# A change to a kernel

A Trainium2 kernel in raw Bass for eight cores. Each change is traced through the code before it is run; then its result is given, and at the end why.

## The inputs

From the reference program:

~~~python
D_MODEL = 1024
BATCH = 8
SEQ = 2048
DEPTH = 1
DEC_BATCH = 128
DEC_SEQ = 4
PAST_LEN = 16384
PAGE_SIZE = 128
D_MIX = D_MODEL
D_POOL = D_MIX // 2
D_CONV = D_MIX - D_POOL
POOL_WINDOWS = (2, 4, 8, 16)
N_POOL_GROUPS = len(POOL_WINDOWS)
POOL_GC = D_POOL // N_POOL_GROUPS
POOL_BUF = max(POOL_WINDOWS) - 1
N_CONV_HEADS = 8
CONV_HEAD_DIM = D_CONV // N_CONV_HEADS
CONV_W = 3
D_FF = 2816
D_IN_PROJ = D_POOL + 3 * D_CONV
RMS_EPS = 1e-6
kernel_name = 'hybrid_pool_shortconv_convffn_step'
def setup_inputs(seed: int = 0) -> dict:
    key = jax.random.key(seed)
    ks = jax.random.split(key, 24)
    f32 = jnp.float32
    nrm = lambda k, s, sc: jax.random.normal(k, s, f32) * sc
    return {
        'x_prompt': nrm(ks[0], (BATCH, SEQ, D_MODEL), 1.0),
        'x_sample': nrm(ks[1], (DEC_BATCH, DEC_SEQ, D_MODEL), 1.0),
        'state_pool': nrm(ks[2], (DEPTH, DEC_BATCH, POOL_BUF, D_POOL), 1.0),
        'state_conv': nrm(ks[3], (DEPTH, DEC_BATCH, CONV_W - 1, D_CONV), 1.0),
        'state_ffn': nrm(ks[4], (DEPTH, DEC_BATCH, CONV_W - 1, 2 * D_FF), 1.0),
        'c_prompt': nrm(ks[5], (BATCH, D_MODEL), 1.0),
        'c_sample': nrm(ks[6], (DEC_BATCH, D_MODEL), 1.0),
        'w_ada': nrm(ks[7], (DEPTH, D_MODEL, 6 * D_MODEL), 0.02),
        'b_ada': nrm(ks[8], (DEPTH, 6 * D_MODEL), 0.02),
        'g_pre_mix': 1.0 + nrm(ks[9], (DEPTH, D_MODEL), 0.05),
        'g_post_mix': 1.0 + nrm(ks[10], (DEPTH, D_MODEL), 0.05),
        'g_pre_ffn': 1.0 + nrm(ks[11], (DEPTH, D_MODEL), 0.05),
        'g_post_ffn': 1.0 + nrm(ks[12], (DEPTH, D_MODEL), 0.05),
        'w_in': nrm(ks[13], (DEPTH, D_MODEL, D_IN_PROJ), D_MODEL ** -0.5),
        'pool_w': nrm(ks[14], (DEPTH, N_POOL_GROUPS, POOL_GC, POOL_GC), POOL_GC ** -0.5),
        'pool_scale': 1.0 + nrm(ks[15], (DEPTH, D_POOL), 0.1),
        'conv_w': nrm(ks[16], (DEPTH, CONV_W, D_CONV), CONV_W ** -0.5),
        'w_out': nrm(ks[17], (DEPTH, D_MIX, D_MODEL), D_MIX ** -0.5),
        'ffn_w_up': nrm(ks[18], (DEPTH, D_MODEL, 2 * D_FF), D_MODEL ** -0.5),
        'ffn_conv_w': nrm(ks[19], (DEPTH, CONV_W, 2 * D_FF), CONV_W ** -0.5),
        'ffn_w_down': nrm(ks[20], (DEPTH, D_FF, D_MODEL), D_FF ** -0.5),
    }
~~~

## The kernel

This version passes the check below. Parts that the changes do not touch are left out, as marked.

~~~python
import numpy as np
from contextlib import ExitStack
import concourse.bass as bass
import concourse.mybir as mybir
from concourse.bass_utils import run_bass_kernel_spmd
F32 = mybir.dt.float32
BF16 = mybir.dt.bfloat16
AF = mybir.ActivationFunctionType
ALU = mybir.AluOpType
NCORES = 8
D = 1024
KC = 8
T = 2048
NS = 16
DS = 4
TS = NS * DS
# ... lines 17 to 21 left out
WIN = (2, 4, 8, 16)
PB = 15
NV = 196
V_GPRE = 0
V_GFFN = 8
V_BADA = 16
V_PSC = 48
# ... lines 29 to 34 left out
class Region:
# ... lines 36 to 40 left out
    def alias(self, olds):
        for o in olds:
            if o.w is not None:
                self.r.append(o.w)
            self.r.extend(o.r)
# ... lines 46 to 50 left out
class Op:
    __slots__ = ("eng", "fn", "deps", "order", "sig", "need", "dma", "sem", "n", "idx", "cost", "nbytes", "start", "fin")
# ... lines 53 to 59 left out
        self.eng = eng
# ... lines 61 to 67 left out
    def activation(self, out=None, in_=None, func=None, bias=None, scale=None, accum_out=None):
        self.us += 0.2 + 0.0008 * _free(in_) + (0.2 if accum_out is not None else 0.0) + (0.1 if scale is not None else 0.0)
# ... lines 70 to 79 left out
    def tensor_scalar(self, out, a, s1, s2, op0, op1=None):
        self._vec(out, 0.17, 0.0006)
# ... lines 82 to 93 left out
class Sched:
# ... lines 95 to 102 left out
        o.eng = eng
# ... lines 104 to 136 left out
    def op(self, eng, fn, reads=(), writes=(), deps=()):
        return self._mk(eng, fn, reads, writes, deps)
    def dma(self, eng, fn, sem, n, reads=(), writes=(), deps=()):
# ... lines 140 to 221 left out
    def emit(self, eng, e):
        waited = {}
        for o in self.ops[eng]:
# ... lines 225 to 229 left out
            for s, v in need.items():
                if waited.get(s, 0) < v:
# ... lines 232 to 247 left out
def mm_group(out_ap, lhs_list, rhs_list):
    def fn(e):
        n = len(lhs_list)
        inst = None
        for i in range(n):
            inst = e.matmul(out_ap, lhs_list[i], rhs_list[i], start=(i == 0), stop=(i == n - 1))
        return inst
    return fn
def mm_part(out_ap, lhs_list, rhs_list, first, last):
    def fn(e):
        n = len(lhs_list)
        inst = None
        for i in range(n):
            inst = e.matmul(out_ap, lhs_list[i], rhs_list[i], start=(first and i == 0), stop=(last and i == n - 1))
        return inst
    return fn
def tr_group(outs, ins, ident):
    def fn(e):
        inst = None
        for o, i in zip(outs, ins):
            inst = e.transpose(o, i, ident)
        return inst
    return fn
def build_program():
# ... lines 272 to 286 left out
    pw_d = din("pool_w", [128, 512])
# ... lines 288 to 300 left out
    arena = es.enter_context(nc.sbuf_tensor("arena", [128, ARENA_BYTES // 2], BF16))
    cur = [0]
    place = {}
    def alloc(shape, dtype):
        esz = 4 if dtype == F32 else 2
        n = 1
        for s in shape[1:]:
            n *= s
        off = cur[0]
        cur[0] += (n * esz + 31) // 32 * 32
        assert cur[0] <= ARENA_BYTES, ("SBUF arena overflow", cur[0])
        ap = arena[:, off // 2: off // 2 + n * esz // 2]
        if dtype == F32:
            ap = ap.bitcast(F32)
        if len(shape) == 3:
            ap = ap.rearrange("p (a b) -> p a b", b=shape[2])
        elif len(shape) == 4:
            ap = ap.rearrange("p (a b c) -> p a b c", b=shape[2], c=shape[3])
        if shape[0] < 128:
            ap = ap[0:shape[0]]
        place[id(ap)] = (off, off + n * esz)
        return ap
    def overlap(lo, hi, olds):
        return [r for ap, regs in olds if place[id(ap)][0] < hi and lo < place[id(ap)][1] for r in regs]
    VECS = alloc([128, NV], F32)
    VD = alloc([128, 16], F32)
    CTS = alloc([128, KC, 18], F32)
    SC = alloc([128, KC, 18], BF16)
    G18 = alloc([18, D], F32)
    G1T = alloc([128, KC, 17], F32)
    S1T = alloc([128, KC, 17], F32)
# ... lines 332 to 335 left out
    INVC = alloc([128, 4, 16], F32)
# ... lines 337 to 352 left out
    h2a_off = cur[0]
    H2A = alloc([128, KC, 1024], BF16)
    end = cur[0]
    cur[0] = h2a_off
    ROWB1 = alloc([128, D], F32)
    ROWG1 = alloc([128, D], F32)
    assert cur[0] <= end
    cur[0] = end
    win_off = cur[0]
    WINP = alloc([128, KC, 512], BF16)
# ... lines 363 to 369 stand in the diff
    TT_ = [alloc([128, VW], F32) for _ in range(2)]
    SBW = NS * (PB + DS)
    TP = [alloc([128, SBW], F32) for _ in range(2)]
    QB = [alloc([128, 514], F32) for _ in range(4)]
    XC = alloc([128, 512], F32)
    ACC = alloc([128, 512], F32)
    VS = alloc([128, 4, NS, PB + DS], F32)
    QS = alloc([128, 4, NS, 2 + DS], F32)
    XCS = alloc([128, TS], F32)
    ACCS = alloc([128, TS], F32)
    XN1 = [alloc([128, D], BF16) for _ in range(4)]
    x_end = max(cur[0], x_off + 4 * 4096 + NPAIR * 2 * (1024 + TS))
# ... lines 382 to 386 left out
    PADA = [alloc([128, KC, 256], BF16) for _ in range(8)]
    assert cur[0] <= y_end
    cur[0] = y_end
    BYS = alloc([128, KC, TS], BF16)
    GT1P = alloc([128, D], F32)
    GT1S = alloc([128, D], F32)
    XN2 = [alloc([128, D], BF16) for _ in range(4)]
    p1_end = cur[0]
    XNS = QB[0].bitcast(BF16)[:, 0:D]
    G2COLS = 1024 + TS
# ... lines 397 to 401 left out
    TSB = [alloc([128, 4, TS], F32) for _ in range(2)]
# ... lines 403 to 421 left out
    PS = es.enter_context(nc.psum_tensor("ps", [128, 8, 512], F32))
    def psb(b):
        return PS[:, b, :].bitcast(BF16)
# ... lines 425 to 427 left out
    K = Sched()
    R = Region
    r_ps = [R("ps%d" % i) for i in range(8)]
# ... lines 431 to 436 left out
    r_tmp = R("tmp")
    r_vecs, r_vd, r_sc, r_idb, r_invc, r_eps = [R(n) for n in
                                                             ("vecs", "vd", "sc", "idb", "invc", "eps")]
    r_g1, r_s1, r_g2, r_s2 = R("g1"), R("s1"), R("g2"), R("s2")
    r_gt1, r_gt = R("gt1"), R("gt")
# ... lines 442 to 450 left out
    def release_xt(i):
        assert i not in xt_free
        xt_free.append(i)
# ... lines 454 to 477 left out
    def dma1(eng, out_ap, in_ap, reads=(), writes=(), sem=None, deps=()):
        return K.dma(eng, lambda e: [e.dma_start(out=out_ap, in_=in_ap)], sem if sem is not None else next_misc(), 1,
                     reads=reads, writes=writes, deps=deps)
    def flat(ap):
        return ap.rearrange("p k n -> p (k n)")
    def ring_load(src):
        i = ring_i[0] % RING_N
        ring_i[0] += 1
        dma1("pool", flat(RING[i]), src, writes=[r_ring[i]], sem=s_ring[i])
        return i
    def tile_rows(t):
        return (t * 128, 128) if t < 16 else (T, TS)
    ST_SS1, ST_RS1, ST_SSM, ST_RSM, ST_SS2, ST_RS2, ST_SSF, ST_RSF = range(8)
    r_stat = [[R("stat%d_%d" % (k, t)) for t in range(17)] for k in range(8)]
    def rms_act(src_ap, rows, k_ss, k_rs, t, src_regs, junk, r_junk):
        K.op("act", lambda e: e.activation(out=junk, in_=src_ap, func=AF.Square, accum_out=STAT[0:rows, k_ss, t:t + 1]),
             reads=src_regs, writes=[r_stat[k_ss][t], r_junk])
        K.op("act", lambda e: e.activation(out=STAT[0:rows, k_rs, t:t + 1], in_=STAT[0:rows, k_ss, t:t + 1],
                                           func=AF.Sqrt, bias=EPSB[0:rows, :], scale=1.0 / D),
# ... lines 497 to 500 left out
    def load_x(t, src_d, reads=(), deps=(), eng="sp"):
        r0, rows = tile_rows(t)
        xi = next_xt()
        dma1(eng, XT[xi][0:rows, :], src_d[r0:r0 + rows, :], reads=reads, writes=[r_xt[xi]], sem=s_xt[xi] if eng == "sp" else None, deps=deps)
        return xi
    dma1("sp", CTS, cT_d.rearrange("(kc p) s -> p kc s", p=128), writes=[r_sc])
    dma1("sp", IDF, ident_d, writes=[r_tmp])
    dma1("sp", VECS, vecs_d, writes=[r_vecs])
    r_poolw = R("poolw")
    r_win = [R("win%d" % i) for i in range(5)]
    r_wout = [R("wout%d" % i) for i in range(2)]
    r_xn1 = [R("xn1_%d" % i) for i in range(4)]
    r_xn2 = [R("xn2_%d" % i) for i in range(4)]
    r_xns = R("xns")
    xload = {}
    def h_load(t, eng="sp"):
        xload[t] = load_x(t, x_d, eng=eng)
    def h_buf(t):
        return (XN2[0], r_xn2[0]) if t == 16 else (XN1[t % 4], r_xn1[t % 4])
    def h_act(t):
        r0, rows = tile_rows(t)
        xi = xload[t]
        xn, r_xn = h_buf(t)
        rms_act(XT[xi][0:rows, :], rows, ST_SS1, ST_RS1, t, [r_xt[xi]], xn[0:rows, :], r_xn)
    def h_dve(t):
        r0, rows = tile_rows(t)
        xi = xload.pop(t)
        xn, r_xn = h_buf(t)
        rms_recip(rows, ST_RS1, t)
        K.op("dve", lambda e: e.tensor_scalar(xn[0:rows, :], XT[xi][0:rows, :], STAT[0:rows, ST_RS1, t:t + 1], None, ALU.mult),
             reads=[r_xt[xi], r_stat[ST_RS1][t]], writes=[r_xn])
        release_xt(xi)
    for t in range(4):
        h_load(t)
    ada = {}
    r_pada = [R("pada%d" % i) for i in range(8)]
    def ada_src(vec, p):
        k = vec * 4 + p
        if vec < 2:
            return wada1_d[k * 128:(k + 1) * 128, :]
        return wada2_d[(k - 8) * 256:(k - 7) * 256, :].rearrange("(a q) n -> q a n", q=128)
    def ada_load(vec, p, deps=()):
        i = ada_i[0] % 2
# ... lines 544 to 560 stand in the diff
        for g, w in enumerate(WIN):
            for t in range(w - 1):
                inst = e.memset(INVC[:, g, t:t + 1], 1.0 / (t + 1))
            inst = e.memset(INVC[:, g, w - 1:16], 1.0 / w)
        return inst
    K.op("dve", _invc, writes=[r_invc])
    K.op("act", lambda e: e.activation(out=SC, in_=CTS, func=AF.Silu), reads=[r_sc], writes=[r_sc])
    K.op("dve", lambda e: e.tensor_copy(IDB, IDF), reads=[r_tmp], writes=[r_idb])
    def _vd(e):
        e.tensor_scalar(VD[:, 0:8], VECS[:, V_BADA + 8:V_BADA + 16], 1.0, None, ALU.add)
# ... lines 571 to 582 stand in the diff
    r_tp = [R("tp%d" % i) for i in range(2)]
    r_xc, r_acc, r_xcs, r_accs = R("xc"), R("acc"), R("xcs"), R("accs")
    r_vs = [R("vs%d" % i) for i in range(4)]
    r_qs = [R("qs%d" % i) for i in range(4)]
    r_rows1, r_rows2 = R("rows1"), R("rows2")
    r_hb = [[R("hb%d_%d" % (i, k)) for k in range(4)] for i in range(2)]
    r_hs = R("hs")
    r_by = [[R("by%d_%d" % (c, k)) for k in range(KC)] for c in range(4)]
    r_bys = [R("bys%d" % k) for k in range(KC)]
    def _z(e):
        inst = None
        for g in range(4):
            inst = e.memset(VB[g][:, 0:16], 0.0)
        for j in range(4):
            inst = e.memset(QB[j][:, 0:2], 0.0)
        for i in range(2):
            inst = e.memset(TP[i], 0.0)
        return inst
    K.op("pool", _z, writes=r_vb + r_qb + r_tp)
# ... lines 602 to 617 stand in the diff
        outs, ins = [], []
        for kk in range(2):
            for tt in range(4):
                outs.append(psb(bank)[:, kk * 512 + tt * 128:kk * 512 + (tt + 1) * 128])
                ins.append(xns[tt][:, (2 * gi + kk) * 128:(2 * gi + kk + 1) * 128])
        K.op("pe", tr_group(outs, ins, IDB), reads=r_xns_ + [r_idb], writes=[r_ps[bank]])
    def h_ev(gi, bank, eng, GT, ST, r_mod, dst, c0, r_dst):
        def f(e):
            inst = None
            for kk in range(2):
                kc = 2 * gi + kk
                o_, i_ = dst[:, kc, c0:c0 + 512], psb(bank)[:, kk * 512:(kk + 1) * 512]
                if eng == "act":
                    inst = e.activation(out=o_, in_=i_, func=AF.Identity, bias=ST[:, kc, 0:1], scale=GT[:, kc, 0:1])
                else:
                    inst = e.tensor_scalar(o_, i_, GT[:, kc, 0:1], ST[:, kc, 0:1], ALU.mult, ALU.add)
            return inst
        K.op(eng, f, reads=[r_ps[bank]] + r_mod, writes=[r_dst])
    def samp_tr_ev(bank, xn, r_xn, GT, ST, r_mod, dst, c0, r_dst):
        K.op("pe", tr_group([psb(bank)[:, kc * 128:kc * 128 + TS] for kc in range(KC)],
                            [xn[0:TS, kc * 128:(kc + 1) * 128] for kc in range(KC)], IDB[0:TS, 0:TS]),
             reads=[r_xn, r_idb], writes=[r_ps[bank]])
        src = psb(bank).rearrange("p (k n) -> p k n", k=KC)[:, :, 0:TS].rearrange("p k (s r) -> p k s r", r=DS)
        o_ = dst[:, :, c0:c0 + TS].rearrange("p k (s r) -> p k s r", r=DS)
        chain(K, "dve", [lambda e: e.tensor_tensor(o_, src, GT[:, :, 1:17].unsqueeze(3).to_broadcast([128, KC, NS, DS]), ALU.mult),
                         lambda e: e.tensor_tensor(o_, o_, ST[:, :, 1:17].unsqueeze(3).to_broadcast([128, KC, NS, DS]), ALU.add)],
              [r_ps[bank]] + r_mod, [r_dst])
    def h_T(c, gi, bank, eng):
        h_tr(gi, bank, XN1, r_xn1)
        h_ev(gi, bank, eng, G1T, S1T, [r_g1, r_s1], HB[c % 2], 0, r_hb[c % 2][gi])
    def ada_piece(vec, p, bank, dst, r_dst, bcol, gcol):
        wt, r_wt = ada.pop((vec, p))
        def f(e):
            inst = None
            for q in range(2):
                for kc in range(KC):
                    inst = e.matmul(PS[:, bank, q * 18:(q + 1) * 18], wt[:, kc, q * 128:(q + 1) * 128], SC[:, kc, :],
                                    start=(kc == 0), stop=(kc == KC - 1))
            return inst
        op = K.op("pe", f, reads=[r_wt, r_sc], writes=[r_ps[bank]])
        src = PS[:, bank, 0:36].rearrange("p (q s) -> p q s", q=2)[:, :, 0:17]
        d = dst[:, 2 * p:2 * p + 2, :]
        b = (VD if gcol is not None else VECS)[:, bcol + 2 * p:bcol + 2 * p + 2].unsqueeze(2).to_broadcast([128, 2, 17])
        fns = [lambda e: e.tensor_tensor(d, src, b, ALU.add)]
        if gcol is not None:
            g_ = VECS[:, gcol + 2 * p:gcol + 2 * p + 2].unsqueeze(2).to_broadcast([128, 2, 17])
            fns.append(lambda e: e.tensor_tensor(d, d, g_, ALU.mult))
        chain(K, "dve", fns, [r_ps[bank], r_vd, r_vecs], [r_dst])
        return op
    def gate_piece(vec, p, bank, rowb, rowg, r_rows, dstP, dstS, r_dst):
        wt, r_wt = ada.pop((vec, p))
        sl = slice(p * 256, (p + 1) * 256)
        K.op("pe", mm_group(PS[0:18, bank, 0:256], [SC[:, kc, :] for kc in range(KC)], [wt[:, kc, :] for kc in range(KC)]),
             reads=[r_wt, r_sc], writes=[r_ps[bank]])
        chain(K, "dve", [lambda e: e.tensor_tensor(G18[:, sl], PS[0:18, bank, 0:256], rowb[0:18, sl], ALU.add),
                         lambda e: e.tensor_tensor(G18[:, sl], G18[:, sl], rowg[0:18, sl], ALU.mult)],
              [r_ps[bank], r_rows], [r_g18])
        if p == 3:
            scr = dout("scr%d" % vec, [18, D])
            r_scr = R("scr%d" % vec)
            out_ops.append(dma1("sp", scr, G18, reads=[r_g18], writes=[r_scr]))
# ... lines 679 to 696 stand in the diff
    def mm_seq(jobs):
        def f(e):
            inst = None
            for (o_, l_, r_, st, sp_) in jobs:
# ... lines 701 to 708 stand in the diff
                 writes=[r_wout[hb]])
# ... lines 710 to 733 stand in the diff
        for lev in range(g + 1, 0, -1):
            sh = 1 << (lev - 1)
            bounds.append((sh, max(cur_lo, sh)))
            cur_lo = max(cur_lo - sh, 0)
        bounds.reverse()
        srcb, rsrc = V, rV
        for n_, (sh, lo_) in enumerate(bounds):
            dstb, rdst = TT_[n_ % 2], r_tt[n_ % 2]
            K.op("dve", lambda e, dstb=dstb, srcb=srcb, lo_=lo_, sh=sh: e.tensor_tensor(
                dstb[:, lo_:528], srcb[:, lo_:528], srcb[:, lo_ - sh:528 - sh], ALU.add), reads=[rsrc], writes=[rdst])
            srcb, rsrc = dstb, rdst
        Sw, rSw = srcb, rsrc
        Dt, rD = BY[c % 3][:, g, :], r_by[c][g]
        fns = [lambda e: e.scalar_tensor_tensor(Dt, Sw[:, 16:528], 1.0 / w, V[:, 16:528], ALU.mult, ALU.subtract)]
        if c == 0:
# ... lines 749 to 757 stand in the diff
            vf = VS[:, g, :, :].rearrange("p s r -> p (s r)")
            ps3 = PS[:, sbank, 0:TS]
            K.op("act", lambda e: e.activation(out=v3[:, :, PB:PB + DS], in_=ps3.rearrange("p (s r) -> p s r", r=DS),
                                               func=AF.Copy), reads=[r_ps[sbank]], writes=[r_vs[g]])
            srcb, rsrc = vf, r_vs[g]
            for n_ in range(g + 1):
                sh = 1 << n_
                lo_ = sh
                dstb, rdst = TP[n_ % 2], r_tp[n_ % 2]
                K.op("dve", lambda e, dstb=dstb, srcb=srcb, lo_=lo_, sh=sh: e.tensor_tensor(
                    dstb[:, lo_:SBW], srcb[:, lo_:SBW], srcb[:, lo_ - sh:SBW - sh], ALU.add), reads=[rsrc], writes=[rdst])
                srcb, rsrc = dstb, rdst
            s3 = srcb.rearrange("p (s r) -> p s r", r=PB + DS)
# ... lines 771 to 777 stand in the diff
        for hb in range(2):
            op = K.op("pe", mm_group(PS[:, b + hb, :], [POOLW[:, g, :]], [WOUT[:, g, hb * 512:(hb + 1) * 512]]),
                      reads=[r_poolw, r_wout[0]], writes=[r_ps[b + hb]])
        K.op("act", lambda e: e.activation(out=WOUT[:, g, :], in_=PS[:, b:b + 2, :].rearrange("p a n -> p (a n)"), func=AF.Copy),
             reads=[r_ps[b], r_ps[b + 1]], writes=[r_wfold[g]])
    def V_item(c, j, samp):
        bx, bc, bb = 2, 3, 4
        sbank = misc_bank() if samp else None
        for n_, bk in enumerate((bx, bc, bb)):
            K.op("pe", mm_seq(proj(c, bk, WINJ[j], 128 * n_, sbank, 64 * n_)),
                 reads=[r_win[1 + j]] + r_hb[c % 2] + ([r_hs] if samp else []),
                 writes=[r_ps[bk]] + ([r_ps[sbank]] if samp else []))
        w0 = VECS[:, V_CW + 0 * 4 + j:V_CW + 0 * 4 + j + 1]
        w1 = VECS[:, V_CW + 1 * 4 + j:V_CW + 1 * 4 + j + 1]
        w2 = VECS[:, V_CW + 2 * 4 + j:V_CW + 2 * 4 + j + 1]
        Q, rQ = QB[j], r_qb[j]
        K.op("act", lambda e: e.activation(out=XC, in_=PS[:, bx, :], func=AF.Copy), reads=[r_ps[bx]], writes=[r_xc])
        K.op("dve", lambda e: e.tensor_tensor(Q[:, 2:514], PS[:, bc, :], XC, ALU.mult), reads=[r_ps[bc], r_xc], writes=[rQ])
        K.op("act", lambda e: e.activation(out=ACC, in_=Q[:, 2:514], func=AF.Copy, scale=w2), reads=[rQ, r_vecs], writes=[r_acc])
        K.op("dve", lambda e: e.scalar_tensor_tensor(ACC, Q[:, 1:513], w1, ACC, ALU.mult, ALU.add), reads=[rQ, r_vecs], writes=[r_acc])
        K.op("dve", lambda e: e.scalar_tensor_tensor(ACC, Q[:, 0:512], w0, ACC, ALU.mult, ALU.add), reads=[rQ, r_vecs], writes=[r_acc])
        K.op("dve", lambda e: e.tensor_tensor(BY[c % 3][:, 4 + j, :], ACC, PS[:, bb, :], ALU.mult),
             reads=[r_acc, r_ps[bb]], writes=[r_by[c][4 + j]])
        if c < 3:
            K.op("act", lambda e: e.activation(out=Q[:, 0:2], in_=Q[:, 512:514], func=AF.Copy), reads=[], writes=[rQ])
        else:
            K.op("pool", lambda e: e.tensor_copy(NPC[:, j, PB:PB + 2], Q[:, 512:514]), reads=[rQ], writes=[r_npc[4 + j]])
        if samp:
            sb = PS[:, sbank, 0:3 * TS]
            q3 = QS[:, j, :, :]
            a3 = ACCS.rearrange("p (s r) -> p s r", r=DS)
            K.op("act", lambda e: e.activation(out=XCS, in_=sb[:, 0:TS], func=AF.Copy), reads=[r_ps[sbank]], writes=[r_xcs])
            K.op("dve", lambda e: e.tensor_tensor(q3[:, :, 2:6], sb[:, TS:2 * TS].rearrange("p (s r) -> p s r", r=DS),
                                                  XCS.rearrange("p (s r) -> p s r", r=DS), ALU.mult),
                 reads=[r_ps[sbank], r_xcs], writes=[r_qs[j]])
            K.op("act", lambda e: e.activation(out=a3, in_=q3[:, :, 2:2 + DS], func=AF.Copy, scale=w2),
                 reads=[r_qs[j], r_vecs], writes=[r_accs])
            chain(K, "dve", [
                lambda e: e.scalar_tensor_tensor(a3, q3[:, :, 1:1 + DS], w1, a3, ALU.mult, ALU.add),
                lambda e: e.scalar_tensor_tensor(a3, q3[:, :, 0:DS], w0, a3, ALU.mult, ALU.add)], [r_qs[j], r_vecs], [r_accs])
            K.op("dve", lambda e: e.tensor_tensor(BYS[:, 4 + j, :], ACCS, sb[:, 2 * TS:3 * TS], ALU.mult),
                 reads=[r_accs, r_ps[sbank]], writes=[r_bys[4 + j]])
# ... lines 820 to 823 left out
    def post_b1(t, b, xi, k_ss, k_rs, GTt, r_gtt, final):
        r0, rows = tile_rows(t)
        psv = PS[0:rows, b:b + 2, :].rearrange("p a n -> p (a n)")
        rms_act(psv, rows, k_ss, k_rs, t, [r_ps[b], r_ps[b + 1]], TMP[0:rows, :], r_tmp)
        rms_recip(rows, k_rs, t)
        K.op("dve", lambda e: e.scalar_tensor_tensor(TMP[0:rows, :], psv, STAT[0:rows, k_rs, t:t + 1], GTt[0:rows, :],
                                                     ALU.mult, ALU.mult),
             reads=[r_ps[b], r_ps[b + 1], r_stat[k_rs][t], r_gtt], writes=[r_tmp])
        K.op("dve",
             lambda e: e.tensor_tensor(XT[xi][0:rows, :], TMP[0:rows, :], XT[xi][0:rows, :], ALU.add),
             reads=[r_tmp], writes=[r_xt[xi]])
        return dma1("sp", y_d[r0:r0 + rows, :], XT[xi][0:rows, :], reads=[r_xt[xi]], writes=[r_yd[t]], sem=s_o_xt[xi])
    def O_mm(t, b):
        r0, rows = tile_rows(t)
        if t == 16:
            lhs = [BYS[:, kc, :] for kc in range(KC)]
            rr = r_bys
        else:
            lhs = [BY[(t // 4) % 3][:, kc, (t % 4) * 128:(t % 4 + 1) * 128] for kc in range(KC)]
            rr = r_by[t // 4]
        for hb in range(2):
            K.op("pe", mm_group(PS[0:rows, b + hb, :], lhs, [WOUT[:, kc, hb * 512:(hb + 1) * 512] for kc in range(KC)]),
                 reads=rr + r_wfold + [r_wout[1]], writes=[r_ps[b + hb]])
        GTt = GT1S if t == 16 else GT1P
        post_b1(t, b, oload[t], ST_SSM, ST_RSM, GTt, r_gt1, False)
    def b2_buf(t):
        return (XNS, r_xns) if t == 16 else (XN2[t % 4], r_xn2[t % 4])
# ... lines 851 to 855 left out
    def b2_dve(t):
        r0, rows = tile_rows(t)
        xi = oload.pop(t)
        xn, r_xn = b2_buf(t)
        rms_recip(rows, ST_RS2, t)
        K.op("dve", lambda e: e.tensor_scalar(xn[0:rows, :], XT[xi][0:rows, :], STAT[0:rows, ST_RS2, t:t + 1], None, ALU.mult),
             reads=[r_xt[xi], r_stat[ST_RS2][t]], writes=[r_xn])
        release_xt(xi)
    r_h2 = [[R("h2_%d_%d" % (c, k)) for k in range(4)] for c in range(4)]
    r_h2s = R("h2s")
    def h2_T(c, gi, bank, eng):
# ... lines 867 to 873 stand in the diff
            h2_T(c, gi, misc_bank(), "act" if gi < 3 else "dve")
    def o_tile(t, b):
        O_load(t)
        O_mm(t, b)
    def b2(t):
        b2_act(t)
        b2_dve(t)
# ... lines 881 to 932 stand in the diff
                    ada_piece(4, k, misc_bank(), G2T, r_g2, 8, V_GFFN)
                else:
                    ada_piece(3, k - 4, misc_bank(), S2T, r_s2, V_BADA + 16, None)
                if k < 6:
                    ada_load(*((4, k + 2) if k < 2 else (3, k - 2)))
        if n == 8:
            for t in (14, 15):
                h_load(t)
    p1x = ([(HB[i], r_hb[i]) for i in range(2)] + [(HS, [r_hs]), (POOLW, [r_poolw])] +
           [(ap, [rr]) for aps, rs in ((VB, r_vb), (TT_, r_tt), (TP, r_tp), (QB, r_qb), (XN1, r_xn1)) for ap, rr in zip(aps, rs)] +
           [(XC, [r_xc]), (ACC, [r_acc]), (XCS, [r_xcs]), (ACCS, [r_accs]), (VS, r_vs), (QS, r_qs)])
    for rr in [r for c in (2, 3) for r in r_h2[c]] + [r_h2s, r_gt]:
        rr.alias(r_win)
    r_xns.alias(r_qb[0:1] + r_qb[1:2])
    gate2 = [lambda p=p: gate_piece(5, p, 6 + p % 2, ROWB2, ROWG2, r_rows2, GTP, GTS, r_gt) for p in range(4)]
    ffn_wi = {}
    def ffn_load(gi, i):
        if i < NPAIR and (gi, i) not in ffn_wi:
            ffn_wi[(gi, i)] = ring_load(wup_d[i * 128:(i + 1) * 128, :])
    def state_out():
        out_ops.append(dma1("sp", nps_d, VS.rearrange("p a b c -> p (a b c)"), reads=r_vs, deps=[last_p]))
        out_ops.append(dma1("sp", ncs_d, QS.rearrange("p a b c -> p (a b c)"), reads=r_qs, deps=[last_p]))
        out_ops.append(dma1("sp", npc_d, flat(NPC), reads=r_npc))
# ... lines 956 to 962 left out
    p1x.append((QB[0], [r_xns]))
    for ap, rr in zip(TB2, r_t2):
        rr.alias(overlap(place[id(ap)][0], place[id(ap)][1], p1x))
    def g_alias(i):
# ... lines 967 to 970 left out
        r_g[i].alias(regs)
        r_gs[i // 2].alias(regs)
    for rr in r_usb + r_tsb:
        rr.alias(r_win)
# ... lines 975 to 980 left out
    p1y = ([(WOUT, r_wout + r_wfold), (BY[0], r_by[0] + r_by[3]), (BY[1], r_by[1]), (BYS, r_bys), (GT1P, [r_gt1]), (GT1S, [r_gt1])] +
           [(ap, [rr]) for ap, rr in zip(XN2, r_xn2)])
    def load_wdn(q):
        lo = place[id(WDN)][0] + q * 4 * D
        r_wdn[q].alias(overlap(lo, lo + 4 * D, p1y))
        dma1("pool", flat(WDN[:, 2 * q:2 * q + 2, :]), wdn_d[:, 2 * q * D:(2 * q + 2) * D], writes=[r_wdn[q]])
    def fw_of(kk, c):
        return VECS[:, V_FW + kk * NCH + c:V_FW + kk * NCH + c + 1]
    def corr_compute():
        w0 = VECS[:, V_FW:V_FW + NCH]
        w1 = VECS[:, V_FW + NCH:V_FW + 2 * NCH]
        tmp = TSB[0].rearrange("p c n -> p (c n)")[:, 0:NCH]
        h0, h1 = HALO[:, :, 0], HALO[:, :, 1]
        K.op("pool", lambda e: e.tensor_tensor(CORR[:, :, 1], h1, w0, ALU.mult), reads=r_halo + [r_vecs], writes=[r_corr])
        K.op("pool", lambda e: e.tensor_tensor(CORR[:, :, 0], h0, w0, ALU.mult), reads=r_halo + [r_vecs], writes=[r_corr])
        K.op("pool", lambda e: e.tensor_tensor(tmp, h1, w1, ALU.mult), reads=r_halo + [r_vecs], writes=[r_tsb[0]])
# ... lines 997 to 1002 left out
    def ffn_group(gi, hook):
        samp = (gi == 1)
        Hx = H2B if samp else H2A
        h2r = [r for c in (2 * gi, 2 * gi + 1) for r in r_h2[c]] + ([r_h2s] if samp else [])
        fix = []
        def chunk(i, ab):
# ... lines 1009 to 1011 left out
            wi = ffn_wi[(gi, i)]
            b0 = next_pair()
            bs = 6 + pb % 2
            psv = PS[:, b0:b0 + 2, :].rearrange("p a n -> p (a n)")
            psx = PS[:, bs, q * TS:(q + 1) * TS]
            jobs = []
            for kc in range(KC):
                l_ = RING[wi][:, kc, ab * 128:(ab + 1) * 128]
                st, sp_ = kc == 0, kc == KC - 1
                if samp:
                    jobs.append((psx, l_, Hx[:, kc, 1024:1024 + TS], st, sp_))
                jobs.append((PS[:, b0, :], l_, Hx[:, kc, 0:512], st, sp_))
                jobs.append((PS[:, b0 + 1, :], l_, Hx[:, kc, 512:1024], st, sp_))
            rp = [r_ps[b0], r_ps[b0 + 1]]
            K.op("pe", mm_seq(jobs), reads=[r_ring[wi]] + h2r, writes=rp + ([r_ps[bs]] if samp else []))
            ti = ab * NT2 + i % NT2
            tv, rT = TB2[ti], r_t2[ti]
            if samp:
# ... lines 1030 to 1032 left out
            def f_t0(e):
                e.activation(out=hdst, in_=psv[:, 1022:1024], func=AF.Copy)
                return e.activation(out=tv, in_=psv, func=AF.Copy, scale=fw_of(2, c))
# ... lines 1036 to 1298 left out
    return tuple(np.ascontiguousarray(a.astype(np.float32)) for a in (y_p, y_s, npp, ncp, nfp, nps, ncs, nfs))
~~~

## The check

Each version is built for the chip and then run in the instruction-level simulator with its race detector on. The run must end, and the outputs must be finite and agree with the reference within bounds. A version can fail by a data race, a semaphore race, a deadlock, NaN or inf, wrong values, a read of memory that it has not written, or a refusal by the build. The simulator fills memory that was never written with NaN and refuses most reads of bytes that still belong to an earlier tile.

## Change 1, to the kernel above

~~~diff
--- before.py
+++ after.py
@@ -363,7 +363,7 @@
     WINJ = [alloc([128, KC, 384], BF16) for _ in range(4)]
     x_off = cur[0]
     HB = [alloc([128, KC, 512], BF16) for _ in range(2)]
-    HS = alloc([128, KC, TS], BF16)
+    HS = alloc([128, KC, TS + 16], BF16)
     POOLW = alloc([128, 4, 128], BF16)
     VW = 528
     VB = [alloc([128, VW], F32) for _ in range(4)]
@@ -544,17 +544,19 @@
         ada_i[0] += 1
         dma1("pool", RING[i].rearrange("p (a k) n -> p a (k n)", k=4), ada_src(vec, p), writes=[r_ring[i]], sem=s_ring[i], deps=deps)
         ada[(vec, p)] = (RING[i], r_ring[i])
-    for v, vec in enumerate((1, 0)):
+    for p in range(4):
+        ada[(1, p)] = (PADA[4 + p], r_pada[4 + p])
+        ada[(0, p)] = (PADA[p], r_pada[p])
+    def pada_load(vec):
         for p in range(4):
-            dma1("pool", flat(PADA[v * 4 + p]), ada_src(vec, p), writes=[r_pada[v * 4 + p]])
-            ada[(vec, p)] = (PADA[v * 4 + p], r_pada[v * 4 + p])
+            ap, rr = ada[(vec, p)]
+            dma1("pool", flat(ap), ada_src(vec, p), writes=[rr])
+    pada_load(1)
     dma1("pool", flat(WINP), winp_d, writes=[r_win[0]])
     PWF = TMP[:, 128:128 + 512]
     r_pwf = R("pwf")
-    dma1("pool", PWF, pw_d, writes=[r_pwf])
     def winj_load(j):
         dma1("pool", flat(WINJ[j]), winj_d[j * 128:(j + 1) * 128, :], writes=[r_win[1 + j]])
-    winj_load(0)
     K.op("dve", lambda e: e.memset(EPSB, EPS), writes=[r_eps])
     def _invc(e):
         inst = None
@@ -571,12 +573,6 @@
         return e.tensor_scalar(VD[:, 8:16], VECS[:, V_BADA + 24:V_BADA + 32], 1.0, None, ALU.add)
     K.op("dve", _vd, reads=[r_vecs], writes=[r_vd])
     r_g18 = R("g18")
-    def _pw(e):
-        inst = None
-        for g in range(4):
-            inst = e.tensor_scalar(POOLW[:, g, :], PWF[:, g * 128:(g + 1) * 128], VECS[:, V_PSC + g:V_PSC + g + 1], None, ALU.mult)
-        return inst
-    K.op("dve", _pw, reads=[r_pwf, r_tmp, r_vecs], writes=[r_poolw])
     r_vb = [R("vb%d" % i) for i in range(4)]
     r_qb = [R("qb%d" % i) for i in range(4)]
     r_tt = [R("tt%d" % i) for i in range(2)]
@@ -602,16 +598,13 @@
     for t in range(4):
         h_act(t)
         h_dve(t)
-    h_load(16)
-    h_act(16)
-    h_dve(16)
-    winj_load(1)
-    h_load(4, "pool")
-    h_load(5, "pool")
-    winj_load(2)
-    h_load(6, "pool")
-    h_load(7, "pool")
-    winj_load(3)
+    for t in range(4, 8):
+        h_load(t, "pool")
+    pada_load(0)
+    winj_load(0)
+    dma1("pool", PWF, pw_d, writes=[r_pwf])
+    for j in range(1, 4):
+        winj_load(j)
     dma1("pool", VS.rearrange("p a b c -> p (a b c)"), stp_d, writes=r_vs)
     dma1("pool", QS.rearrange("p a b c -> p (a b c)"), stc_d, writes=r_qs)
     def h_tr(gi, bank, xns, r_xns_):
@@ -679,18 +672,20 @@
             K.dma("sp", lambda e: [e.dma_start(out=dstP, in_=scr[0:1, :].to_broadcast([128, D]))] +
                   [e.dma_start(out=dstS[r:TS:DS, :], in_=scr[1:1 + NS, :]) for r in range(DS)], next_misc(), 1 + DS,
                   reads=[r_scr], writes=[r_dst])
-    start_banks = [6, 7, 0, 1]
-    for gi in range(4):
-        h_tr(gi, start_banks[gi], XN1, r_xn1)
-    for p in range(4):
-        ada_piece(1, p, 4 + p % 2, G1T, r_g1, 0, V_GPRE)
-    for p in range(4):
-        ada_piece(0, p, 4 + p % 2, S1T, r_s1, V_BADA, None)
-    for gi in range(4):
-        h_ev(gi, start_banks[gi], ("act", "dve")[gi % 2], G1T, S1T, [r_g1, r_s1], HB[0], 0, r_hb[0][gi])
-    samp_tr_ev(2, XN2[0], r_xn2[0], G1T, S1T, [r_g1, r_s1], HS, 0, r_hs)
+    def h_ev0(gi, bank, eng, dst, r_dst):
+        def f(e):
+            inst = None
+            for kk in range(2):
+                kc = 2 * gi + kk
+                o_, i_ = dst[:, kc, 0:512], psb(bank)[:, kk * 512:(kk + 1) * 512]
+                if eng == "act":
+                    inst = e.activation(out=o_, in_=i_, func=AF.Copy, scale=G1T[:, kc, 0:1])
+                else:
+                    inst = e.tensor_scalar(o_, i_, G1T[:, kc, 0:1], None, ALU.mult)
+            return inst
+        K.op(eng, f, reads=[r_ps[bank], r_g1], writes=[r_dst])
     misc_b = [0]
-    misc_set = [[6, 7, 1]]
+    misc_set = [[6, 7, 0, 1]]
     def misc_bank():
         misc_b[0] += 1
         return misc_set[0][misc_b[0] % len(misc_set[0])]
@@ -701,8 +696,10 @@
                 inst = e.matmul(o_, l_, r_, start=st, stop=sp_)
             return inst
         return f
-    for rr in r_wout + [r for c in range(2) for r in r_by[c]]:
-        rr.alias(r_pada)
+    for rr in r_wout:
+        rr.alias(r_pada[0:4])
+    for rr in [r for c in range(2) for r in r_by[c]]:
+        rr.alias(r_pada[4:8])
     def wout_load():
         for hb in range(2):
             dma1("pool", WOUT[:, 4 * hb:4 * hb + 4, :], wout_d[4 * hb * 128:(4 * hb + 4) * 128, :].rearrange("(k q) n -> q k n", q=128),
@@ -710,24 +707,34 @@
         K.dma("pool", lambda e: [e.dma_start(out=ROWB1[0:18, :], in_=rows_d[0:1, :].to_broadcast([18, D])),
                                  e.dma_start(out=ROWG1[0:18, :], in_=rows_d[1:2, :].to_broadcast([18, D]))], next_misc(), 2,
               writes=[r_rows1])
-    def proj(c, bank, wt, col0, sbank, scol):
+    def proj(c, bank, wt, col0, sbank, scol, ns=TS):
         jobs = []
         for kc in range(KC):
             w = wt[:, kc, col0:col0 + 128]
             jobs.append((PS[:, bank, :], w, HB[c % 2][:, kc, :], kc == 0, kc == KC - 1))
             if sbank is not None:
-                jobs.append((PS[:, sbank, scol:scol + TS], w, HS[:, kc, :], kc == 0, kc == KC - 1))
+                jobs.append((PS[:, sbank, scol:scol + ns], w, HS[:, kc, 0:ns], kc == 0, kc == KC - 1))
         return jobs
     p_n = [0]
     def P_item(c, g, samp):
+        op, sbank = P_mm(c, g, samp)
+        P_win(c, g, samp, sbank)
+        return op
+    def P_mm(c, g, samp):
         w = WIN[g]
         p_n[0] += 1
-        BP = 0 if p_n[0] <= 6 and p_n[0] % 2 == 0 else 5
+        BP = 2 if p_n[0] <= 8 and p_n[0] % 2 == 0 else 5
         sbank = misc_bank() if samp else None
-        op = K.op("pe", mm_seq(proj(c, BP, WINP, g * 128, sbank, 0)), reads=[r_win[0]] + r_hb[c % 2] + ([r_hs] if samp else []),
+        op = K.op("pe", mm_seq(proj(c, BP, WINP, g * 128, sbank, 0, TS + 16)), reads=[r_win[0]] + r_hb[c % 2] + ([r_hs] if samp else []),
                   writes=[r_ps[BP]] + ([r_ps[sbank]] if samp else []))
         V, rV = VB[g], r_vb[g]
+        if samp:
+            K.op("act", lambda e: e.activation(out=V[:, 0:16], in_=PS[:, sbank, TS:TS + 16], func=AF.Copy), reads=[r_ps[sbank]], writes=[rV])
         K.op("act", lambda e: e.activation(out=V[:, 16:528], in_=PS[:, BP, :], func=AF.Copy), reads=[r_ps[BP]], writes=[rV])
+        return op, sbank
+    def P_win(c, g, samp, sbank):
+        w = WIN[g]
+        V, rV = VB[g], r_vb[g]
         bounds = []
         cur_lo = 16
         scur = 0
@@ -749,9 +756,9 @@
             fns.append(lambda e: e.tensor_tensor(Sw[:, 16:32], Sw[:, 16:32], INVC[:, g, :], ALU.mult))
             fns.append(lambda e: e.tensor_tensor(Dt[:, 0:16], Sw[:, 16:32], V[:, 16:32], ALU.subtract))
         chain(K, "dve", fns, [rSw, rV, r_invc], [rD, rSw])
-        if c < 3:
+        if c in (0, 2):
             K.op("act", lambda e: e.activation(out=V[:, 1:16], in_=V[:, 513:528], func=AF.Copy), reads=[], writes=[rV])
-        else:
+        elif c == 3:
             K.op("pool", lambda e: e.tensor_copy(NPC[:, g, 0:PB], V[:, 513:528]), reads=[rV], writes=[r_npc[g]])
         if samp:
             v3 = VS[:, g, :, :]
@@ -771,7 +778,6 @@
             K.op("dve", lambda e: e.scalar_tensor_tensor(BYS[:, g, :].rearrange("p (s r) -> p s r", r=DS), s3[:, :, PB:PB + DS],
                                                          1.0 / w, v3[:, :, PB:PB + DS], ALU.mult, ALU.subtract),
                  reads=[rsrc, r_vs[g]], writes=[r_bys[g]])
-        return op
     r_wfold = [R("wfold%d" % g) for g in range(4)]
     def wfold(g):
         b = 0 if g % 2 == 0 else 6
@@ -867,7 +873,6 @@
         h_tr(gi, bank, XN2, r_xn2)
         dst, c0 = (H2A if c < 2 else H2B), (c % 2) * 512
         h_ev(gi, bank, eng, G2T, S2T, [r_g2, r_s2], dst, c0, r_h2[c][gi])
-    gate1 = [lambda p=p: gate_piece(2, p, p % 2, ROWB1, ROWG1, r_rows1, GT1P, GT1S, r_gt1) for p in range(4)]
     H2Areg = [r_h2[c][k] for c in range(2) for k in range(4)]
     def h2_all(c):
         for gi in range(4):
@@ -881,52 +886,92 @@
     later = {}
     def at(n, f):
         later.setdefault(n, []).append(f)
+    raw_banks = [6, 7, 0, 1]
+    for gi in range(4):
+        h_tr(gi, raw_banks[gi], XN1, r_xn1)
+    for p in range(4):
+        ada_piece(1, p, 4 + p % 2, G1T, r_g1, 0, V_GPRE)
+    for gi in range(4):
+        h_ev0(gi, raw_banks[gi], ("act", "dve")[gi % 2], HB[0], r_hb[0][gi])
+    for g in range(4):
+        P_mm(0, g, False)
+    for t in range(4, 8):
+        h_act(t)
+        h_dve(t)
+    for gi in range(4):
+        h_tr(gi, 3 + gi % 2, XN1, r_xn1)
+        h_ev0(gi, 3 + gi % 2, "act", HB[1], r_hb[1][gi])
+    h_load(16)
+    h_act(16)
+    h_dve(16)
+    for p in range(4):
+        ada_piece(0, p, 3 + p % 2, S1T, r_s1, V_BADA, None)
+    for g in range(4):
+        P_win(0, g, False, None)
+        P_mm(1, g, False)
+    for gi in range(4):
+        h_ev(gi, raw_banks[gi], ("act", "dve")[gi % 2], G1T, S1T, [r_g1, r_s1], HB[0], 0, r_hb[0][gi])
+    for gi in range(4):
+        h_T(1, gi, misc_bank(), ("act", "dve")[gi % 2])
+    samp_tr_ev(misc_bank(), XN2[0], r_xn2[0], G1T, S1T, [r_g1, r_s1], HS, 0, r_hs)
+    K.op("act", lambda e: e.activation(out=HS[:, :, TS:TS + 16], in_=HB[1][:, :, 496:512], func=AF.Copy), reads=r_hb[1], writes=[r_hs])
+    def _pw(e):
+        inst = None
+        for g in range(4):
+            inst = e.tensor_scalar(POOLW[:, g, :], PWF[:, g * 128:(g + 1) * 128], VECS[:, V_PSC + g:V_PSC + g + 1], None, ALU.mult)
+        return inst
+    K.op("dve", _pw, reads=[r_pwf, r_tmp, r_vecs], writes=[r_poolw])
+    for t in range(8, 12):
+        h_load(t, "pool")
+    wout_load()
+    for p in range(2):
+        ada_load(2, p)
+    for k, (c, j) in enumerate(((0, 0), (1, 0), (0, 1), (1, 1), (0, 2), (0, 3), (1, 2), (1, 3))):
+        if k == 6:
+            for gi in range(4):
+                h_T(2, gi, misc_bank(), "act" if gi < 3 else "dve")
+        V_item(c, j, c == 1)
+        if k < 4:
+            P_win(1, k, False, None)
+        if k in (2, 3):
+            for t in (8, 9) if k == 2 else (10, 11):
+                h_act(t)
+                h_dve(t)
+    for p in range(4):
+        gate_piece(2, p, misc_bank(), ROWB1, ROWG1, r_rows1, GT1P, GT1S, r_gt1)
+        if p < 2:
+            ada_load(2, p + 2)
+        else:
+            ada_load(4, p - 2)
+        if p == 1:
+            for t in (12, 13):
+                h_load(t, "pool")
+    for g in range(4):
+        wfold(g)
+    misc_set[0] = [6, 7]
     LAG = 8
-    for n in range(16):
+    for n in range(8, 16):
         c, s = n // 4, n % 4
-        samp = (c == 1)
-        if n == 6:
-            misc_set[0] = [6, 7]
-        if 0 <= n - LAG:
-            o_tile(n - LAG, 0)
+        samp = (c == 2)
+        o_tile(n - LAG, 0)
         if n == LAG + 5:
             for rr in H2Areg:
                 rr.alias([r_rows1])
             h2_all(0)
         if 0 <= n - LAG - 1:
             b2(n - LAG - 1)
-        if c < 3:
-            for t in ({1: [0, 1], 2: [2, 3]} if c == 0 else {0: [0, 1], 1: [2, 3]}).get(s, []):
-                t = 4 * (c + 1) + t
+        if n in (8, 9):
+            for t in ((12, 13) if n == 8 else (14, 15)):
                 h_act(t)
                 h_dve(t)
-        if n == 2:
-            for t in range(8, 12):
-                h_load(t, "pool")
-            wout_load()
-            for p in range(2):
-                ada_load(2, p)
-        if n == 6:
-            for t in (12, 13):
-                h_load(t, "pool")
-        if c < 3 and s == (3 if c == 0 else 2):
+        if n == 10:
             for gi in range(4):
-                h_T(c + 1, gi, misc_bank(), "act" if gi < 3 else "dve")
+                h_T(3, gi, misc_bank(), "act" if gi < 3 else "dve")
         if n == 12:
             for rr in r_by[3]:
                 rr.alias(r_by[0])
         last_p = P_item(c, s, samp)
-        V_item(c, s, samp)
-        if n == 7:
-            for g in range(4):
-                wfold(g)
-        if n in (6, 7):
-            for p in (2 * (n - 6), 2 * (n - 6) + 1):
-                gate1[p]()
-                if p < 2:
-                    ada_load(2, p + 2)
-                else:
-                    ada_load(4, p - 2)
+        V_item(c, s, False)
         if 9 <= n < 13:
             for k in (2 * (n - 9), 2 * (n - 9) + 1):
                 if k < 4:
~~~

### Trace

1. The hunks, in order.
- `HS` grows from 64 to 80 columns per kc.
- The ada weights for vec 1 go to `PADA[4..7]` and for vec 0 to `PADA[0..3]`. `pada_load(1)` comes early and `pada_load(0)` later.
- The `PWF`, `winj_load` and `_pw` code moves later. Loads of tiles 4 to 7 come ahead of `pada_load(0)` on pool, and tile 16 moves later.
- The startup block (transposes, eight `ada_piece` calls, evictions, sample transpose) is removed at its old place. `h_ev0` evicts without the shift. `misc_set` is [6,7,0,1].
- The aliases split: `r_wout` takes `r_pada[0:4]`, and `r_by[0..1]` take `r_pada[4:8]`.
- `proj` gains `ns`, and `P_item` splits into `P_mm` and `P_win`. `BP` is 2 or 5. The halo copy runs for c 0 and 2 only.
- A new startup sequence stands before a main loop that now starts at n = 8.

2. Space. From `x_off`: HB 16384, HS now 1280, POOLW 1024, VB 8448, TT_ 4224, TP 2432, QB 8320, XC and ACC 4096, VS 4864, QS 1536, XCS and ACCS 512, XN1 8192. The sum is 61312. `x_end` is the maximum of that and `x_off + 4 * 4096 + NPAIR * 2 * (1024 + TS)`. With 22 pairs (2816/128) the second term is 64256, so the growth of 256 bytes disappears in the maximum. Later overlays of this part go through `overlap(...)`, which reads `place`, so shifted addresses follow.

3. Do pool values without the shift give right results? `P_mm(0, g)` and `P_mm(1, g)` run on G·xn. The missing shift adds a constant k to every V. `P_win` computes window mean minus V, and k drops out. At the start, `V[:, 0:16]` is zero and `INVC` divides by t+1, so the first 15 positions also cancel. The mathematics holds for chunks 0 and 1, whose halos are both unshifted: c = 0 copies `V[:, 513:528]` into `V[:, 1:16]`, and `P_mm(1, g)` then writes only 16:528.

4. Chunk 2 uses the shifted HB, so its halo must be shifted. The copy is skipped for c = 1. `HS[:, :, TS:TS + 16]` takes `HB[1][:, :, 496:512]` after `h_T(1, ...)`, which wrote shifted values. `P_mm(2, g, True)` projects 80 columns and copies `PS[:, sbank, TS:TS + 16]` to `V[:, 0:16]`. Index 0 is position −16 and index 15 is −1, as needed. The c = 2 copy serves c = 3, and NPC gets shifted values.

5. Do the raw transposes in banks 6, 7, 0, 1 survive until the second eviction `h_ev(gi, raw_banks[gi], ...)`? In between, vec 1 pieces use 4 and 5, P_mm takes 5,2,5,2 twice, chunk 1 transposes use 3 and 4, and vec 0 pieces use 3 and 4. `misc_bank()` is first called after that eviction. The contents stay.

6. XN1 and HB lifetimes. `h_T(1)` transposes tiles 4..7 again before `h_act(8)` overwrites XN1[0], with regions `r_xn1`. `h_T(2)` at k = 6 overwrites HB[0]. V items (0,0), (0,1), (0,2), (0,3) stand at k = 0, 2, 4, 5, so every chunk 0 reader precedes it. QB halos advance 0 then 1 for each j. `samp` is true for c = 1 in each j, and HS[0:64] is ready.

7. Sample PSUM groups. In P, the main group and the 80-column group lie in different banks. In V, three groups of 64 columns follow each other in `sbank`. A later `start` clears bits and not data, as the Trainium skill's PSUM page states, and each earlier group is complete.

8. The ada ring: `ada_load(2,0)` and `(2,1)` fill both slots. Each gate piece pops one before (2,2), (2,3), (4,0), (4,1) are loaded. The XT peak falls from five tiles to four at startup. PWF lies in TMP columns 128..639 and `_pw` reads it under `r_pwf`; post_b1 writes TMP only later, behind `_pw` through `r_tmp`.

9. The aliases. The code is `if o.w is not None: self.r.append(o.w)` and `self.r.extend(o.r)`. This is a copy of what the old region holds at the call. Which readers of `r_pada` exist when `rr.alias(r_pada[0:4])` runs? In the old version the eight `ada_piece` calls came before the alias lines. Now the alias lines stand just below `mm_seq`, while the first `ada_piece(1, p, ...)` stands far below, after `later`. At the alias, each `r_pada[i].w` is its load DMA and `r_pada[i].r` has no matmul. So `r_wout` and `r_by` wait for the PADA loads only.

10. Does the BY side close another way? `P_win(0, g)` writes BY[0] on DVE and reads V. V comes from P_mm(0), which reads HB[0], which reads G1T; the four DVE chains that write G1T each wait for the vec 1 matmuls on PADA[4..7]. V items read the later HB, behind the same chain. So every BY[0] and BY[1] write follows those reads transitively, and this half is safe.

11. Does the WOUT side close? `wout_load()` issues on pool `dma1("pool", WOUT[:, 4 * hb:4 * hb + 4, :]...)` with `writes=[r_wout[hb]]`. WOUT is 8·1024·2 = 16384 bytes, the size of PADA[0..3]. Its exact place is in lines left out, but the alias itself says they share bytes. The readers are the `ada_piece(0, p, 3 + p % 2, S1T, ...)` matmuls on PE. The DMA has no reads, and its aliased deps are the PADA[0..3] loads alone.

12. Could pool's queue order cover it? Before WOUT, pool issues the PADA, WINP, WINJ, PWF, VS and QS loads, `h_load(4..7)` and `h_load(8..11)`. Those last ones wait for readers of their XT slot, meaning `h_dve` of tiles up to 7 or of tile 16. Those read XT and STAT, neither of which depends on S1T or on the vec 0 pieces. By program order the DVE work of tile 16 precedes the vec 0 chain, so waiting for it proves nothing about the vec 0 matmuls on PE. The scheduler's body is left out and could change positions, but it is given no edge for this pair. PE must still pass P_mm(0), the chunk 1 transposes and vec 0 while the DMA is free to start.

13. Consequence: WOUT bytes may land in PADA[0..3] while PE loads them as stationary operands. S1T could then be wrong, but the unordered pair of accesses is itself a failure under the detector. The ordering available to a DMA is a semaphore wait at its issuer, as the Trainium skill's DMA page says, and none exists here.

14. Remaining places. `h_ev0` on act uses Copy with a [P,1] scale and PSUM input, a form ACC already uses. On DVE it is a one-scalar multiply from PSUM, which is legal. `wfold` uses banks 0,1 and 6,7 under their regions. The H2A alias of `r_rows1` still occurs at n = 13, after all vec 2 gate pieces.

15. Weighing. The arithmetic, halos, banks and space hold. The fault is the snapshot alias taken before its readers exist: the WOUT load on pool against the vec 0 matmuls on PE is unordered SBUF access. Wrong values could follow from it, but the race would be reported first. The forecast is a data race; the remaining doubt is whether the unseen schedule happens to put a covering wait in front of the WOUT load.

Verdict before the run: it fails with a data race (chance of passing: 12 in 100).

### Result

The version failed with a data race.

~~~text
RaceCondition: Single-core race (core 0)
READ(arena) without proper synchronization with prior op WRITE(arena) that updates misc28 to 16, but this READ only waited on misc28 >= 0. The prior op is SDMA packets on SWDGE queue 0 (qPoolDynamic) engines 0,1,2,3,4,5,6,7,8,9,10,11,12,13,14,15 (#24 on engine 0).
Prior Instruction I-7094 :  PL DMACopy out=[dt.bfloat16@arena_set+80224:[[105984, 128], [1024, 4], [1, 1024]]] in=[dt.float32@w_out_set:[[1024, 128], [131072, 4], [1, 1024]]] queue=qPoolDynamic mode=Copy oob_is_err=True cce_op=AluOpType.bypass single_packet=False ant_dge_precooked=False  update:S[misc28]+=16
Current Instruction I-223 :  PE Matmult out=[dt.float32@ps_set+1536:[[4096, 128], [1, 18]]] in=[dt.bfloat16@arena_set+720:[[105984, 128], [1, 18]], dt.bfloat16@arena_set+80224:[[105984, 128], [1, 128]]] start_tensor_calc=True stop_tensor_calc=False tile_size=(128, 128) tile_position=(0, 0) 
~~~

## Trying a fix

Steps 9 to 12 found it: the `WOUT` load I-7094 (misc28) and the PE matmul I-223 both use `arena_set+80224`, the start of `PADA[0]`; output `ps_set+1536` is bank 3, the first vec 0 piece. The alias must be taken after both sets of `ada_piece` reads.

~~~diff
--- before.py
+++ after.py
@@ -697,8 +697,4 @@
             return inst
         return f
-    for rr in r_wout:
-        rr.alias(r_pada[0:4])
-    for rr in [r for c in range(2) for r in r_by[c]]:
-        rr.alias(r_pada[4:8])
     def wout_load():
         for hb in range(2):
@@ -907,4 +903,8 @@
     for p in range(4):
         ada_piece(0, p, 3 + p % 2, S1T, r_s1, V_BADA, None)
+    for rr in r_wout:
+        rr.alias(r_pada[0:4])
+    for rr in [r for c in range(2) for r in r_by[c]]:
+        rr.alias(r_pada[4:8])
     for g in range(4):
         P_win(0, g, False, None)
~~~

At the new place all eight pieces stand in `r_pada[i].r`, and the first writes of `r_by` in `P_win(0, g)` and of `r_wout` in `wout_load()` are still to come, so both inherit the PE reads. All edges point backwards in program order, so no cycle arises, and no space changes. The remaining risk is a fault that the race hid: reuse of a misc semaphore in the new order, or a value error in the new startup. Chance of passing: 84 in 100.

The patched version passed the check.

The run confirms that reads recorded before the snapshot order the `WOUT` load behind them; the patched version was not run on a chip. The patch cures the fault. It orders that load after the vec 0 matmuls, an overlap that was never safe. "must be taken after both sets" is too strong: `r_wout` needs only the vec 0 reads, and by step 10 BY is ordered without the alias. The `r_by` move was not tested alone.

## Why change 1 failed

The rule comes from the code: `alias` copies `o.w` and `o.r` as they stand at the call, so a reader traced later is not inherited.

In the starting kernel all eight `ada_piece` calls stood above the alias lines, and that protected WOUT.

A chip could be harmed too: the Trainium skill's DMA page says that any semaphore wait of a DMA happens on the issuing sequencer before dispatch, and no printed dependency made the pool queue wait for the matmuls.

The trace in hindsight. Step 9 decided it, and steps 11 to 13 followed it to the WOUT load.

Step 8 is false: "The XT peak falls from five tiles to four". `h_dve` releases tiles 0 to 3 before `h_load(16)`, and tile 16 before tiles 4 to 7 load, so the old startup peak was also four.

Step 14 is false: Copy with a [P,1] scale and PSUM input is called "a form ACC already uses". ACC reads `Q[:, 2:514]` in SBUF; the printed form with PSUM input is `f_t0`.

Step 2 (NPAIR), step 11 (WOUT's place) and step 12 (the scheduler) rested on left-out lines. The message settles the shared address and that no covering wait existed. The pass of the patched version supports the halo and shift reasoning in steps 3 and 4.

To carry over. When a change moves the readers of an aliased buffer, or the call that snapshots its accesses, check that the call still comes after the last reader and before the first overwriting operation, unless another chain of dependencies already orders a later reader before the overwrite, as in step 10.
